# A change to a kernel

A Trainium2 kernel in raw Bass. Each change is traced through the code before it is run; then its result is given, and at the end why.

## The inputs

From the reference program:

~~~python
D_MODEL = 1024
BATCH = 1
SEQ = 4096
DEPTH = 1
POOL_WIDTH = 256
POOL_GROUPS = 4
POOL_WINDOWS = (2, 4, 8, 16)
CONV_WIDTH = 256
CONV_KERNEL = 31
HEAD_DIM = 64
N_Q_HEADS = 8
N_KV_HEADS = 2
Q_PER_KV = N_Q_HEADS // N_KV_HEADS
ATTN_WIDTH = N_Q_HEADS * HEAD_DIM
KV_WIDTH = N_KV_HEADS * HEAD_DIM
WINDOW = 128
BLOCK = 128
D_MIX = POOL_WIDTH + CONV_WIDTH + ATTN_WIDTH
D_IN = 2 * POOL_WIDTH + 3 * CONV_WIDTH + 2 * ATTN_WIDTH + 2 * KV_WIDTH
EPS = 1e-6
kernel_name = "hybrid_pool_conv_swa_block"
_drawn_inputs = setup_inputs
def setup_inputs(seed: int = 0) -> dict:
    key = jax.random.key(seed)
    ks = jax.random.split(key, 14)
    f32 = jnp.float32
    gw = POOL_WIDTH // POOL_GROUPS
    x = jax.random.normal(ks[0], (BATCH, SEQ, D_MODEL), f32)
    ln_g = 1.0 + 0.05 * jax.random.normal(ks[1], (DEPTH, D_MODEL), f32)
    w_in = jax.random.normal(ks[2], (DEPTH, D_MODEL, D_IN), f32) * D_MODEL ** -0.5
    pool_w = jax.random.normal(ks[3], (DEPTH, POOL_GROUPS, gw, gw), f32) * gw ** -0.5
    pool_scale = 0.5 + 0.05 * jax.random.normal(ks[4], (DEPTH, POOL_WIDTH), f32)
    conv_dw = jax.random.normal(ks[5], (DEPTH, CONV_KERNEL, CONV_WIDTH), f32) * CONV_KERNEL ** -0.5
    conv_b = 0.02 * jax.random.normal(ks[6], (DEPTH, CONV_WIDTH), f32)
    conv_ln_g = 1.0 + 0.05 * jax.random.normal(ks[7], (DEPTH, CONV_WIDTH), f32)
    conv_ln_b = 0.02 * jax.random.normal(ks[8], (DEPTH, CONV_WIDTH), f32)
    conv_pw = jax.random.normal(ks[9], (DEPTH, CONV_WIDTH, CONV_WIDTH), f32) * CONV_WIDTH ** -0.5
    attn_sinks = 0.5 * jax.random.normal(ks[10], (DEPTH, N_Q_HEADS), f32)
    w_out = jax.random.normal(ks[11], (DEPTH, D_MIX, D_MODEL), f32) * D_MIX ** -0.5
    final_g = 1.0 + 0.05 * jax.random.normal(ks[12], (D_MODEL,), f32)
    return {"x": x, "ln_g": ln_g, "w_in": w_in, "pool_w": pool_w, "pool_scale": pool_scale,
            "conv_dw": conv_dw, "conv_b": conv_b, "conv_ln_g": conv_ln_g, "conv_ln_b": conv_ln_b,
            "conv_pw": conv_pw, "attn_sinks": attn_sinks, "w_out": w_out, "final_g": final_g}
def setup_inputs(seed=0):
    import zlib
    import numpy as np
    out = dict(_drawn_inputs(seed))
    spreads = {}
    factors = {'ln_g': 2.748,
     'pool_scale': 4.61,
     'conv_b': 8.0,
     'conv_ln_g': 5.353,
     'conv_ln_b': 31.468,
     'attn_sinks': 18.457}
    for name, (base, spread) in spreads.items():
        noise = np.random.default_rng([zlib.crc32(name.encode()), seed]).standard_normal(out[name].shape)
        drawn = base * np.exp(spread * noise) if base else spread * noise
        out[name] = __import__('jax').numpy.asarray(drawn.astype(out[name].dtype))
    for name, factor in factors.items():
        out[name] = (out[name] * factor).astype(out[name].dtype)
    return out
~~~

## The kernel

This version passes the check below. Parts that the changes do not touch are left out, as marked.

~~~python
from contextlib import ExitStack
import concourse.bass as bass
from concourse import mybir
F32 = mybir.dt.float32
F32R = mybir.dt.float32r
ALU = mybir.AluOpType
ACT = mybir.ActivationFunctionType
P = 128
D = 1024
S = 4096
KT = D // P
TB = 512
NB = S // TB
SUB = TB // P
POOL_W = 256
CONV_W = 256
TAPS = 31
HEADS = 8
# ... lines 19 to 23 left out
EPS = 1e-6
MASKED = -1e30
# ... lines 26 to 31 stand in the diff
COL_CA = COL_GP + POOL_W
COL_CB = COL_CA + CONV_W
COL_GC = COL_CB + CONV_W
COL_Q = COL_GC + CONV_W
# ... lines 36 to 39 left out
def need(engine, sem, count):
    if not isinstance(count, int) or count > 0:
        engine.wait_ge(sem, count)
class Carrier:
    def __init__(self, nc, ctx, name):
        self.nc = nc
        self.cell = ctx.enter_context(nc.sbuf_tensor(name, [P, 2], F32))
        self.ready = ctx.enter_context(nc.semaphore(name + "_ready"))
# ... lines 48 to 50 left out
    def dve_wait(self, dve, sem, count):
        dve.wait_ge(sem, count)
        if not isinstance(count, int):
            self.nc.vector.tensor_copy(self.cell[:, 0:1], self.cell[:, 1:2])
    def pool_wait(self, pool, sem, count):
        pool.wait_ge(sem, count)
        if not isinstance(count, int):
            self.nc.gpsimd.tensor_tensor(self.cell[:, 0:1], self.cell[:, 1:2], self.cell[:, 1:2], ALU.add)
def identity(nc, pool, ident, sem):
    nc.gpsimd.memset(ident[:], 0.0).then_inc(sem, 1)
    pool.wait_ge(sem, 1)
# ... lines 62 to 69 stand in the diff
        self.squares = sb("squares", [P, D])
        self.sumsq = sb("sumsq", [P, SUB])
        self.meansq = sb("meansq", [P, SUB])
        self.rstd = sb("rstd", [P, SUB])
        self.neg_half = sb("neg_half", [P, SUB])
        self.gain = sb("gain", [P, KT])
# ... lines 76 to 82 stand in the diff
        self.half_ready = sem("half_ready")
        self.squared = sem("x_squared")
        self.rstd_steps = sem("rstd_steps")
        self.scaled = sem("x_scaled")
        self.turned = sem("x_turned")
        self.hi_done = sem("xT_hi_done")
        self.lo_done = sem("xT_lo_done")
    def load(self, sp, n):
        need(sp, self.turned, KT * n)
        for s in range(SUB):
            sp.dma_start(self.xs[:, s, :], self.x[0, bass.ds(n * TB + s * P, P), :]).then_inc(self.loaded[s], 16)
    def load_gain(self, sp):
        with self.nc.allow_non_contiguous_dma(reason="1024 values, once"):
            sp.dma_start(self.gain[:], self.ln_g[0].rearrange("(k p) -> p k", p=P)).then_inc(self.gain_loaded, 16)
    def square(self, act, n):
        for s in range(SUB):
            act.wait_ge(self.loaded[s], 16 * n + 16)
            if not isinstance(n, int) or n > 0 or s > 0:
                act.wait_ge(self.squared, SUB * n + s)
            self.nc.scalar.activation(self.squares[:], self.xs[:, s, :], ACT.Square,
                                      accum_out=self.sumsq[:, s:s + 1]).then_inc(self.squared, 1)
# ... lines 104 to 108 left out
    def scale(self, pool, n):
        nc = self.nc
        self.carrier.pool_wait(pool, self.squared, SUB * n + SUB)
        nc.gpsimd.tensor_scalar(self.meansq[:], self.sumsq[:], 1.0 / D, EPS, ALU.mult, ALU.add).then_inc(self.rstd_steps, 1)
# ... lines 113 to 115 left out
        for s in range(SUB):
            nc.gpsimd.tensor_scalar(self.xs[:, s, :], self.xs[:, s, :], self.rstd[:, s:s + 1], 1.0,
                                    ALU.mult, ALU.mult).then_inc(self.scaled, 1)
    def transpose(self, pe, n, k):
        if k == 0:
# ... lines 121 to 141 stand in the diff
    nc.tensor.matmul(out, w_hi, x_hi, start=first, stop=False)
    nc.tensor.matmul(out, w_lo, x_hi, start=False, stop=False)
    return nc.tensor.matmul(out, w_hi, x_lo, start=False, stop=last)
class Weights:
    def __init__(self, nc, ctx, w_in, cols, stage, tag):
        self.nc, self.w_in, self.cols, self.stage = nc, w_in, cols, stage
        n = len(cols)
        self.hi = ctx.enter_context(nc.sbuf_tensor(tag + "w_hi", [P, n, KT, CHUNK], F32R))
        self.lo = ctx.enter_context(nc.sbuf_tensor(tag + "w_lo", [P, n, KT, CHUNK], F32R))
        sem = lambda name: ctx.enter_context(nc.semaphore(tag + name))
        self.loaded = [sem("w_loaded0"), sem("w_loaded1")]
        self.hi_done = sem("w_hi_done")
        self.lo_done = sem("w_lo_done")
    def load(self, sp, c):
# ... lines 156 to 158 left out
        for half, first in enumerate(firsts):
            sp.dma_start(self.stage[c % 2][:, :, half * P:(half + 1) * P],
                         self.w_in[0, :, first:first + P].rearrange("(k p) c -> p k c", p=P)).then_inc(self.loaded[c % 2], 16)
# ... lines 162 to 168 left out
    def split_hi(self, act, c):
        act.wait_ge(self.loaded[c % 2], 32 * (c // 2) + 32)
        for staged, hi in self.parts(c, self.hi):
            last = self.nc.scalar.activation(hi, staged, ACT.Copy)
        last.then_inc(self.hi_done, 1)
    def split_lo(self, dve, c):
        dve.wait_ge(self.hi_done, c + 1)
        for (staged, lo), (_, hi) in zip(self.parts(c, self.lo), self.parts(c, self.hi)):
            last = self.nc.vector.tensor_tensor(lo, staged, hi.bitcast(F32), ALU.subtract)
        last.then_inc(self.lo_done, 1)
def attention_phase(nc, x, ln_g, w_in, attn_sinks, y_scratch):
    ctx = ExitStack()
    with ctx:
        sb = lambda name, shape, dt=F32: ctx.enter_context(nc.sbuf_tensor("a_" + name, shape, dt))
# ... lines 183 to 189 stand in the diff
        q = sb("q", [P, GROUP, TB])
        k = sb("k", [P, P + TB])
# ... lines 192 to 197 left out
        bias = sb("bias", [P, HEADS, 2 * P])
# ... lines 199 to 203 left out
        sinkexp = sb("sinkexp", [P, 2, HEADS])
        rowsum = sb("rowsum", [P, 2, HEADS])
# ... lines 206 to 213 stand in the diff
        bias_ready = sem("bias_ready")
        bias_step = sem("bias_step")
        proj_full = sem("proj_full")
        proj_free = [sem("proj_free0"), sem("proj_free1")]
# ... lines 218 to 235 left out
        SLOT = {name: p for p, name in enumerate(
# ... lines 237 to 240 left out
        def filled(n, p):
            return USES * n + p + (1 if early(n, p) else 0)
        def earlier(n, p):
            return USES // 2 * n + p // 2 - (0 if p % 2 or early(n, p) else 1)
# ... lines 245 to 248 left out
        def _(sp):
# ... lines 250 to 252 left out
            sp.dma_start(sinks[:], attn_sinks[0:1, :].to_broadcast([P, HEADS])).then_inc(sinks_loaded, 16)
# ... lines 254 to 267 left out
        def _(pool):
# ... lines 269 to 277 left out
            def alibi(lo, hi, steps):
# ... lines 279 to 281 left out
                last.then_inc(bias_step, 1)
                pool.wait_ge(bias_step, steps + 1)
                part = bias[:, :, lo:hi]
                nc.gpsimd.affine_select(out=part, in_=part, compare_op=ALU.is_ge, fill=MASKED, base=P - lo,
                                        pattern=[[0, HEADS], [-1, hi - lo]], channel_multiplier=1).then_inc(bias_step, 1)
# ... lines 287 to 394 left out
        def _(dve):
# ... lines 396 to 429 left out
            def output(n, j, at):
# ... lines 431 to 433 left out
                nc.vector.tensor_copy(y[:, :, j * P:(j + 1) * P],
                                      proj[at[1] % 2][:].rearrange("p (t c) -> p t c", t=GROUP)).then_inc(proj_free[at[1] % 2], 1)
# ... lines 436 to 458 left out
        def _(pe):
            def weight(name):
                c, half = (0, "kv".index(name)) if name in "kv" else (1 + 2 * (name[0] == "g") + int(name[1]) // 2, int(name[1]) % 2)
                return lambda part, kk: part[:, c, kk, half * P:(half + 1) * P]
            def project(n, name, between=None):
                p = slot(name)
                wt = weight(name)
                need(pe, proj_free[p % 2], earlier(n, p))
                if isinstance(n, int) and n == 0:
                    pe.wait_ge(w.lo_done, {"k": 1, "v": 1, "q": 3, "g": 5}[name[0]])
                for kk in range(KT):
                    if name == "k":
                        pe.wait_ge(st.lo_done, KT * n + kk + 1)
                    last = split3(nc, proj[p % 2][:], wt(w.hi, kk), wt(w.lo, kk), st.hi[:, kk, :], st.lo[:, kk, :],
                                  kk == 0, kk == KT - 1)
                    if between and kk < KT - 1:
                        between(kk)
                last.then_inc(proj_full, 1)
            def scores(n, j):
                m = 4 * n + j
                for kv in range(KV):
                    rows = slice(kv * HD, (kv + 1) * HD)
                    need(pe, score_taken, 2 * (m - 1) + kv + 1)
                    for t in range(GROUP):
                        h = kv * GROUP + t
                        last = nc.tensor.matmul(score[h // 2][:, h % 2, :], q[rows, t, j * P:(j + 1) * P],
                                                k[rows, j * P:(j + 2) * P], start=True, stop=True)
                    last.then_inc(score_full, 1)
            def turn_probs(m, j, kv):
                for kt in range(2):
# ... lines 489 to 491 left out
                    for t in range(GROUP):
                        last = nc.tensor.transpose(st.turn[kt][:, t * P:(t + 1) * P],
                                                   probs[:, j % 2, kv * GROUP + t, kt * P:(kt + 1) * P], st.ident[:])
                    last.then_inc(p_turned, 1)
            def attend(m, j, at):
                p = at[1]
                need(pe, proj_free[p % 2], earlier(*at))
                pe.wait_ge(pT_act, 2 * m + 2)
                pe.wait_ge(pT_dve, 2 * m + 2)
                for kt in range(2):
                    for kv in range(KV):
                        rows = slice(kv * HD, (kv + 1) * HD)
                        last = nc.tensor.matmul(proj[p % 2][rows, :], v[:, j + kt, rows], pT[:, kt, kv, :],
                                                start=(kt == 0), stop=(kt == 1))
# ... lines 506 to 514 stand in the diff
                    project(n, "v", lambda kk: turn_probs(4 * n - 1, 3, kk // 3 - 1) if kk in (3, 6) else None)
                    attend(4 * n - 1, 3, (n, slot("o3")))
                project(n, "q0")
                need(pe, score_taken, 8 * n)
                pe.wait_ge(proj_free[1], earlier(n, slot("v")) + 1)
                for s in range(SUB):
                    last = nc.tensor.transpose(score[0][:].rearrange("p a b -> p (a b)")[:, s * P:(s + 1) * P],
                                               vT[:, s * P:(s + 1) * P], st.ident[:])
                last.then_inc(v_turned, 1)
                for t in range(1, GROUP):
                    project(n, f"q{t}")
                pe.wait_ge(v_ready, n + 1)
                for name in ("q2", "q3"):
                    pe.wait_ge(proj_free[slot(name) % 2], earlier(n, slot(name)) + 1)
                for j in range(SUB):
# ... lines 530 to 532 left out
                    else:
                        m = 4 * n + j - 1
                        project(n, f"g{j}", lambda kk: turn_probs(m, j - 1, kk // 3 - 1) if kk in (3, 6) else None)
# ... lines 536 to 542 left out
def mixer_phase(nc, x, ln_g, w_in, pool_w, pool_scale, conv_dw, conv_b, conv_ln_g, conv_ln_b, conv_pw, y_scratch):
    ctx = ExitStack()
    with ctx:
        sb = lambda name, shape, dt=F32: ctx.enter_context(nc.sbuf_tensor("m_" + name, shape, dt))
# ... lines 547 to 553 stand in the diff
        sig = sb("sig", [P, 2, TB])
        h = sb("h", [P, 2, PAD + TB])
        conv = sb("conv", [P, 2, TB])
        taps = sb("taps", [P, 2, TAPS])
        conv_bias = sb("conv_bias", [P, 2])
        ln_gain = sb("ln_gain", [P, 2])
        ln_bias = sb("ln_bias", [P, 2])
        stats = sb("stats", [P, SUB, 6])
# ... lines 562 to 567 stand in the diff
        u = sb("u", [P, 2, HALO + TB])
        sums = sb("sums", [P, 2, 2, HALO + TB])
        diff = sb("diff", [P, 2, TB])
# ... lines 571 to 595 stand in the diff
        stats_done = sem("stats_done")
        meanvar_done = sem("meanvar_done")
        rstd_step = sem("rstd_step")
        z_done = sem("z_done")
        z_turned = sem("z_turned")
        hs_done = sem("hs_done")
# ... lines 602 to 611 stand in the diff
        def filled(n, p):
            return USES * n + p + 1 - (0 if early(n, p) else 2)
        def earlier(n, p):
            return USES // 2 * n + p // 2 - (0 if early(n, p) else 1)
        block = ctx.enter_context(nc.Block())
        @block.sync
        def _(sp):
# ... lines 619 to 621 left out
            w.load(sp, 1)
            with nc.allow_non_contiguous_dma(reason="per-channel constants, once"):
# ... lines 624 to 665 stand in the diff
            st.prepare(pool, carrier)
            st.scale(pool, 0)
            def window_sums(n):
                pool.wait_ge(proj_free[0], earlier(n, SLOT["u0"]) + 1)
                pool.wait_ge(proj_free[1], earlier(n, SLOT["u1"]) + 1)
                step = 4 * n
                for i in range(2):
                    cur, width = u[:, i, :], 1
                    for level in range(2 * (i + 1)):
                        dst = sums[:, i, level % 2, :]
                        add = nc.gpsimd.tensor_tensor(dst[:, 2 * width:], cur[:, 2 * width:], cur[:, width:HALO + TB - width],
                                                      ALU.add)
                        cur, width = dst, 2 * width
                        if level < 2 * i + 1:
                            add.then_inc(pool_step, 1)
                            step += 1
                            pool.wait_ge(pool_step, step)
                    add.then_inc(sums_done, 1)
            def window_diffs(n):
                for i in range(2):
                    pool.wait_ge(means_done, 2 * n + i + 1)
                    if isinstance(n, int) and n == 0:
                        nc.gpsimd.tensor_tensor(diff[:, i, 0:HALO], diff[:, i, 0:HALO], widen[:, i, :],
                                                ALU.mult).then_inc(widen_ready, 1)
                        pool.wait_ge(widen_ready, 2 + i)
                    nc.gpsimd.tensor_tensor(diff[:, i, :], diff[:, i, :], u[:, i, HALO:], ALU.subtract).then_inc(diff_done, 1)
# ... lines 692 to 713 stand in the diff
            for c in range(5):
                w.split_hi(act, c)
            act.wait_ge(small_loaded, SMALL)
            def from_proj(n, name, out, func, scale=1.0):
# ... lines 718 to 728 stand in the diff
                    for g in (2 * i, 2 * i + 1):
                        half = slice(g % 2 * 64, g % 2 * 64 + 64)
                        last = nc.scalar.activation(diff[half, i, :], sums[half, i, g % 2, HALO:], ACT.Copy,
                                                    scale=1.0 / POOL_WINDOWS[g])
                    last.then_inc(means_done, 1)
            def body(n, more):
# ... lines 735 to 742 stand in the diff
                else:
                    act.wait_ge(diff_done, 2 * n)
                    nc.scalar.activation(u[:, :, 0:HALO], u[:, :, TB:], ACT.Copy).then_inc(u_halo, 1)
                    act.wait_ge(u_halo, n)
# ... lines 747 to 765 stand in the diff
            carrier.prepare(dve)
            nc.vector.memset(h[:, :, 0:PAD], 0.0).then_inc(halo_zero, 1)
            nc.vector.memset(u[:, :, 0:HALO], 0.0).then_inc(halo_zero, 1)
            for c in range(5):
# ... lines 770 to 775 stand in the diff
                nc.vector.tensor_scalar(count[half, g // 2, :], count[half, g // 2, :], 1.0 / window, 1.0, ALU.mult,
# ... lines 777 to 779 left out
            dve.wait_ge(taps_ready, 1)
# ... lines 781 to 806 stand in the diff
                    nc.vector.bn_stats(stats[:, s, :], tok[s // 2][:, s % 2, :]).then_inc(stats_done, 1)
# ... lines 808 to 862 stand in the diff
                p, c = SLOT[name], CHUNK_OF[name[:-1]]
                cols = slice(int(name[-1]) * P, int(name[-1]) * P + P)
                need(pe, proj_free[p % 2], earlier(n, p))
                if isinstance(n, int) and n == 0:
                    pe.wait_ge(w.lo_done, c + 1)
                for kk in range(KT):
                    if name == "cb0":
                        pe.wait_ge(st.lo_done, KT * n + kk + 1)
                    last = split3(nc, proj[p % 2][:], w.hi[:, c, kk, cols], w.lo[:, c, kk, cols], st.hi[:, kk, :],
                                  st.lo[:, kk, :], kk == 0, kk == KT - 1)
                    if between:
                        between(kk)
                last.then_inc(proj_full, 1)
            def turn_conv(n):
                for i in range(2):
                    pe.wait_ge(tap_done[i], TAPS * n + TAPS)
                for b in range(2):
                    for s in (2 * b, 2 * b + 1):
                        for i in range(2):
                            last = nc.tensor.transpose(tok[b][:, s % 2, i * P:(i + 1) * P],
                                                       conv[:, i, s * P:(s + 1) * P], st.ident[:])
                    last.then_inc(conv_turned, 1)
            def turn_z(n):
                pe.wait_ge(z_done, SUB * n + SUB)
                for i in range(2):
                    for s in range(SUB):
                        last = nc.tensor.transpose(feat[i][:, s * P:(s + 1) * P], z[:, s, i * P:(i + 1) * P], st.ident[:])
                    last.then_inc(z_turned, 1)
            def pointwise(n, at):
                pe.wait_ge(hs_done, 2 * n + 2)
                for o in range(2):
                    p = at[1] + o
                    need(pe, proj_free[p % 2], earlier(at[0], p))
                    for i in range(2):
# ... lines 897 to 921 stand in the diff
                else:
# ... lines 923 to 929 stand in the diff
            turn_conv(NB - 1)
            turn_z(NB - 1)
            pointwise(NB - 1, (NB, 0))
def output_phase(nc, x, w_out, final_g, y_scratch, out):
    ctx = ExitStack()
    with ctx:
        sb = lambda name, shape, dt=F32: ctx.enter_context(nc.sbuf_tensor("o_" + name, shape, dt))
        sem = lambda name: ctx.enter_context(nc.semaphore("o_" + name))
        pool_carrier = Carrier(nc, ctx, "o_pool_carrier")
        w_hi = sb("w_hi", [P, KT, D], F32R)
        w_lo = sb("w_lo", [P, KT, D], F32R)
        stage = sb("stage", [P, 2, D])
        y = sb("y", [P, KT, TB])
# ... lines 943 to 952 left out
        acc = [ctx.enter_context(nc.psum_tensor(f"o_acc{b}", [P, TB], F32)) for b in range(4)]
# ... lines 954 to 965 left out
        rstd_step = sem("rstd_step")
# ... lines 967 to 970 left out
        def _(sp):
# ... lines 972 to 974 left out
            def load_w(k):
                need(sp, w_lo_done, k - 1)
                dst = stage[:, k % 2, :]
                if k < Y_ATTN:
                    sp.dma_start(dst, w_out[0, k * P:(k + 1) * P, :]).then_inc(w_loaded[k % 2], 16)
                else:
                    for half in range(2):
                        row = POOL_W + CONV_W + (half * GROUP + k - Y_ATTN) * HD
                        sp.dma_start(dst[half * HD:(half + 1) * HD], w_out[0, row:row + HD, :]).then_inc(w_loaded[k % 2], 16)
# ... lines 984 to 988 left out
            sp.dma_start(gain[:], final_g.rearrange("(a d) -> a d", a=1).to_broadcast([P, D])).then_inc(gain_loaded, 16)
# ... lines 990 to 1138 left out
~~~

## The check

Each version is built for the chip and then run in the instruction-level simulator with its race detector on. The run must end, and the outputs must be finite and agree with the reference within bounds. A version can fail by a data race, a semaphore race, a deadlock, NaN or inf, wrong values, a read of memory that it has not written, or a refusal by the build. The simulator fills memory that was never written with NaN and refuses most reads of bytes that still belong to an earlier tile.

## Change 1, to the kernel above

~~~diff
--- before.py
+++ after.py
@@ -26,6 +26,7 @@
 CHUNK = 256
 POOL_WINDOWS = (2, 4, 8, 16)
 HALO = 16
+TURNS = 4
 PAD = TAPS - 1
 COL_U = 0
 COL_GP = COL_U + POOL_W
@@ -62,8 +63,8 @@
     nc.gpsimd.affine_select(out=ident[:], in_=ident[:], compare_op=ALU.not_equal, fill=1.0,
                             base=0, pattern=[[-1, P]], channel_multiplier=1).then_inc(sem, 1)
 class XStage:
-    def __init__(self, nc, ctx, x, ln_g, tag):
-        self.nc, self.x, self.ln_g = nc, x, ln_g
+    def __init__(self, nc, ctx, x, ln_g, turn, tag):
+        self.nc, self.x, self.ln_g, self.turn = nc, x, ln_g, turn
         sb = lambda name, shape, dt=F32: ctx.enter_context(nc.sbuf_tensor(tag + name, shape, dt))
         sem = lambda name: ctx.enter_context(nc.semaphore(tag + name))
         self.xs = sb("xs", [P, SUB, D])
@@ -76,7 +77,6 @@
         self.ident = sb("ident", [P, P])
         self.hi = sb("xT_hi", [P, KT, TB], F32R)
         self.lo = sb("xT_lo", [P, KT, TB], F32R)
-        self.turn = [ctx.enter_context(nc.psum_tensor(f"{tag}turn{b}", [P, TB], F32)) for b in range(2)]
         self.loaded = [sem(f"x_loaded{s}") for s in range(SUB)]
         self.gain_loaded = sem("gain_loaded")
         self.ident_ready = sem("ident_ready")
@@ -121,21 +121,21 @@
             pe.wait_ge(self.scaled, SUB * n + SUB)
             if isinstance(n, int) and n == 0:
                 pe.wait_ge(self.ident_ready, 2)
-        if k >= 2:
-            pe.wait_ge(self.lo_done, KT * n + k - 1)
+        if k >= TURNS:
+            pe.wait_ge(self.lo_done, KT * n + k - TURNS + 1)
         for s in range(SUB):
-            last = self.nc.tensor.transpose(self.turn[k % 2][:, s * P:(s + 1) * P],
+            last = self.nc.tensor.transpose(self.turn[k % TURNS][:, s * P:(s + 1) * P],
                                             self.xs[:, s, k * P:(k + 1) * P], self.ident[:])
         last.then_inc(self.turned, 1)
     def split_hi(self, act, n, k):
         if isinstance(n, int) and n == 0 and k == 0:
             act.wait_ge(self.gain_loaded, 16)
         act.wait_ge(self.turned, KT * n + k + 1)
-        self.nc.scalar.activation(self.hi[:, k, :], self.turn[k % 2][:], ACT.Copy,
+        self.nc.scalar.activation(self.hi[:, k, :], self.turn[k % TURNS][:], ACT.Copy,
                                   scale=self.gain[:, k:k + 1]).then_inc(self.hi_done, 1)
     def split_lo(self, dve, n, k):
         dve.wait_ge(self.hi_done, KT * n + k + 1)
-        self.nc.vector.scalar_tensor_tensor(out=self.lo[:, k, :], in0=self.turn[k % 2][:],
+        self.nc.vector.scalar_tensor_tensor(out=self.lo[:, k, :], in0=self.turn[k % TURNS][:],
                                             scalar=self.gain[:, k:k + 1], in1=self.hi[:, k, :].bitcast(F32),
                                             op0=ALU.mult, op1=ALU.subtract).then_inc(self.lo_done, 1)
 def split3(nc, out, w_hi, w_lo, x_hi, x_lo, first, last):
@@ -183,7 +183,11 @@
         sem = lambda name: ctx.enter_context(nc.semaphore("a_" + name))
         pool_carrier = Carrier(nc, ctx, "a_pool_carrier")
         dve_carrier = Carrier(nc, ctx, "a_dve_carrier")
-        st = XStage(nc, ctx, x, ln_g, "a_")
+        bank = lambda name, shape: ctx.enter_context(nc.psum_tensor("a_" + name, shape, F32))
+        proj = [bank(f"proj{b}", [P, TB]) for b in range(2)]
+        score = [bank(f"score{b}", [P, 2, 2 * P]) for b in range(4)]
+        turn = [bank(f"turn{b}", [P, TB]) for b in range(2)]
+        st = XStage(nc, ctx, x, ln_g, turn + [score[b].rearrange("p a b -> p (a b)") for b in (2, 3)], "a_")
         probs = sb("probs", [P, 2, HEADS, 2 * P])
         stage = [probs[:, b].rearrange("p h j -> p (h j)").rearrange("p (k c) -> p k c", k=KT) for b in range(2)]
         w = Weights(nc, ctx, w_in, [COL_K, (COL_Q, 0), (COL_Q, 1), (COL_GA, 0), (COL_GA, 1)], stage, "a_")
@@ -206,8 +210,6 @@
         denom = sb("denom", [P, 2, HEADS])
         inv = sb("inv", [P, 2, HEADS])
         neg_one = sb("neg_one", [P, HEADS])
-        proj = [ctx.enter_context(nc.psum_tensor(f"a_proj{b}", [P, TB], F32)) for b in range(2)]
-        score = [ctx.enter_context(nc.psum_tensor(f"a_score{b}", [P, 2, 2 * P], F32)) for b in range(4)]
         consts = sem("consts")
         halo_zero = sem("halo_zero")
         sinks_loaded = sem("sinks_loaded")
@@ -506,9 +508,9 @@
                 last.then_inc(proj_full, 1)
             def body(n):
                 first = isinstance(n, int) and n == 0
-                st.transpose(pe, n, 0)
-                st.transpose(pe, n, 1)
-                project(n, "k", lambda kk: st.transpose(pe, n, kk + 2) if kk + 2 < KT else None)
+                for kk in range(TURNS):
+                    st.transpose(pe, n, kk)
+                project(n, "k", lambda kk: st.transpose(pe, n, kk + TURNS) if kk + TURNS < KT else None)
                 if first:
                     project(n, "v")
                 else:
@@ -547,7 +549,11 @@
         sem = lambda name: ctx.enter_context(nc.semaphore("m_" + name))
         pool_carrier = Carrier(nc, ctx, "m_pool_carrier")
         dve_carrier = Carrier(nc, ctx, "m_dve_carrier")
-        st = XStage(nc, ctx, x, ln_g, "m_")
+        bank = lambda name, shape: ctx.enter_context(nc.psum_tensor("m_" + name, shape, F32))
+        proj = [bank(f"proj{b}", [P, TB]) for b in range(2)]
+        tok = [bank(f"tok{b}", [P, 2, CONV_W]) for b in range(2)]
+        feat = [bank(f"feat{b}", [P, TB]) for b in range(2)]
+        st = XStage(nc, ctx, x, ln_g, [bank(f"turn{b}", [P, TB]) for b in range(2)] + feat, "m_")
         stage_buf = sb("stage", [P, 2, KT, CHUNK])
         w = Weights(nc, ctx, w_in, [COL_CB, COL_CA, COL_U, COL_GP, COL_GC], [stage_buf[:, 0], stage_buf[:, 1]], "m_")
         CHUNK_OF = {"cb": 0, "ca": 1, "u": 2, "gp": 3, "gc": 4}
@@ -562,6 +568,8 @@
         meanvar = sb("meanvar", [P, SUB, 2])
         var_eps = sb("var_eps", [P, SUB])
         ln_rstd = sb("ln_rstd", [P, SUB])
+        neg_mean = sb("neg_mean", [P, SUB])
+        ln_shift = sb("ln_shift", [P, SUB])
         z = sb("z", [P, SUB, CONV_W])
         hs = sb("hs", [P, 2, TB])
         pw = sb("pw", [P, 2, CONV_W])
@@ -571,25 +579,24 @@
         count = sb("count", [P, 2, HALO])
         widen = sb("widen", [P, 2, HALO])
         pool_lhs = sb("pool_lhs", [P, 2, P])
-        pscale = sb("pscale", [P, 2])
+        pscale = sb("pscale", [P, 2, P])
+        pool_map = sb("pool_map", [P, 2, P])
         gate_p = sb("gate_p", [P, 2, TB])
         gate_c = sb("gate_c", [P, 2, TB])
         y_pool = sb("y_pool", [P, 2, TB])
         y_conv = sb("y_conv", [P, 2, TB])
-        proj = [ctx.enter_context(nc.psum_tensor(f"m_proj{b}", [P, TB], F32)) for b in range(2)]
-        tok = [ctx.enter_context(nc.psum_tensor(f"m_tok{b}", [P, 2, CONV_W], F32)) for b in range(2)]
-        feat = [ctx.enter_context(nc.psum_tensor(f"m_feat{b}", [P, TB], F32)) for b in range(2)]
         small_loaded = sem("small_loaded")
         pool_w_zero = sem("pool_w_zero")
         halo_zero = sem("halo_zero")
         taps_ready = sem("taps_ready")
+        pool_lhs_ready = sem("pool_lhs_ready")
         count_step = sem("count_step")
         widen_ready = sem("widen_ready")
         sums_done = sem("sums_done")
         means_done = sem("means_done")
         proj_full = sem("proj_full")
         proj_free = [sem("proj_free0"), sem("proj_free1")]
-        h_halo = sem("h_halo")
+        h_halo = [sem("h_halo0"), sem("h_halo1")]
         h_ready = sem("h_ready")
         tap_done = [sem("tap_done0"), sem("tap_done1")]
         conv_turned = sem("conv_turned")
@@ -602,10 +609,12 @@
         u_halo = sem("u_halo")
         pool_step = sem("pool_step")
         diff_done = sem("diff_done")
+        y_pool_done = sem("y_pool_done")
+        y_conv_done = sem("y_conv_done")
         y_pool_stored = sem("y_pool_stored")
         y_conv_stored = sem("y_conv_stored")
         SLOT = {name: p for p, name in enumerate(
-            ["cb0", "cb1", "ca0", "ca1", "u0", "u1", "pw0", "pw1", "gp0", "gp1", "gc0", "gc1", "po0", "po1"])}
+            ["cb0", "ca0", "cb1", "ca1", "u0", "u1", "pw0", "pw1", "gp0", "gp1", "gc0", "gc1", "po0", "po1"])}
         USES = len(SLOT)
         def early(n, p):
             return isinstance(n, int) and n == 0 and p < SLOT["pw0"]
@@ -624,42 +633,41 @@
                 for i in range(2):
                     cols = slice(i * P, (i + 1) * P)
                     sp.dma_start(taps[:, i, :], conv_dw[0, :, cols].rearrange("j p -> p j")).then_inc(small_loaded, 16)
-                    for dst, src in ((conv_bias, conv_b), (ln_gain, conv_ln_g), (ln_bias, conv_ln_b), (pscale, pool_scale)):
+                    for dst, src in ((conv_bias, conv_b), (ln_gain, conv_ln_g), (ln_bias, conv_ln_b)):
                         sp.dma_start(dst[:, i:i + 1], src[0, cols].rearrange("(p a) -> p a", a=1)).then_inc(small_loaded, 16)
             sp.dma_start(pw[:], conv_pw[0].rearrange("(i p) d -> p i d", p=P)).then_inc(small_loaded, 16)
+            sp.dma_start(pscale.rearrange("p i d -> p (i d)"), pool_scale[0:1, :].to_broadcast([P, 2 * P])).then_inc(small_loaded, 16)
             sp.wait_ge(pool_w_zero, 1)
             for g in range(4):
                 half = slice(g % 2 * 64, g % 2 * 64 + 64)
-                sp.dma_start(pool_lhs[half, g // 2, half], pool_w[0, g]).then_inc(small_loaded, 16)
+                sp.dma_start(pool_map[half, g // 2, half], pool_w[0, g]).then_inc(small_loaded, 16)
             for c in range(2, 5):
                 w.load(sp, c)
             def store_pool(n):
-                sp.wait_ge(proj_free[0], earlier(n, SLOT["po0"]) + 1)
-                sp.wait_ge(proj_free[1], earlier(n, SLOT["po1"]) + 1)
+                sp.wait_ge(y_pool_done, 2 * n + 2)
                 sp.dma_start(y_scratch[Y_POOL:Y_POOL + 2, :, bass.ds(n * TB, TB)].rearrange("t p c -> p t c"),
                              y_pool[:]).then_inc(y_pool_stored, 16)
-            def store_conv(n, at):
-                sp.wait_ge(proj_free[0], earlier(at[0], at[1]) + 1)
-                sp.wait_ge(proj_free[1], earlier(at[0], at[1] + 1) + 1)
+            def store_conv(n):
+                sp.wait_ge(y_conv_done, 2 * n + 2)
                 sp.dma_start(y_scratch[Y_CONV:Y_CONV + 2, :, bass.ds(n * TB, TB)].rearrange("t p c -> p t c"),
                              y_conv[:]).then_inc(y_conv_stored, 16)
             st.load(sp, 1)
             store_pool(0)
             with sp.Fori(1, NB - 1) as n:
                 st.load(sp, n + 1)
-                store_conv(n - 1, (n, SLOT["pw0"]))
+                store_conv(n - 1)
                 store_pool(n)
-            store_conv(NB - 2, (NB - 1, SLOT["pw0"]))
+            store_conv(NB - 2)
             store_pool(NB - 1)
-            store_conv(NB - 1, (NB, 0))
+            store_conv(NB - 1)
             sp.wait_ge(y_pool_stored, 16 * NB)
             sp.wait_ge(y_conv_stored, 16 * NB)
-        SMALL = 16 * (2 * 5 + 1 + 4)
+        SMALL = 16 * (2 * 4 + 1 + 1 + 4)
         @block.gpsimd
         def _(pool):
             carrier = pool_carrier
             carrier.prepare(pool)
-            nc.gpsimd.memset(pool_lhs[:], 0.0).then_inc(pool_w_zero, 1)
+            nc.gpsimd.memset(pool_map[:], 0.0).then_inc(pool_w_zero, 1)
             for i in range(2):
                 nc.gpsimd.iota(count[:, i, :], pattern=[[1, HALO]], base=1, channel_multiplier=0,
                                allow_small_or_imprecise_dtypes=True).then_inc(count_step, 1)
@@ -692,22 +700,37 @@
             def layer_norm_rstd(n):
                 carrier.pool_wait(pool, meanvar_done, SUB * n + SUB)
                 nc.gpsimd.tensor_scalar(var_eps[:], meanvar[:, :, 1], EPS, 1.0, ALU.add, ALU.mult).then_inc(rstd_step, 1)
-                pool.wait_ge(rstd_step, 2 * n + 1)
+                nc.gpsimd.tensor_scalar(neg_mean[:], meanvar[:, :, 0], -1.0, 1.0, ALU.mult, ALU.mult).then_inc(rstd_step, 1)
+                pool.wait_ge(rstd_step, 4 * n + 2)
                 nc.gpsimd.tensor_tensor(ln_rstd[:], var_eps[:], st.neg_half[:], ALU.pow).then_inc(rstd_step, 1)
+                pool.wait_ge(rstd_step, 4 * n + 3)
+                nc.gpsimd.tensor_tensor(ln_shift[:], neg_mean[:], ln_rstd[:], ALU.mult).then_inc(rstd_step, 1)
+            def gate_conv(n, at):
+                for i in range(2):
+                    pool.wait_ge(proj_free[i], earlier(at[0], at[1] + i) + 1)
+                    nc.gpsimd.tensor_tensor(y_conv[:, i, :], y_conv[:, i, :], gate_c[:, i, :], ALU.mult).then_inc(y_conv_done, 1)
+            def gate_pool(n):
+                for i in range(2):
+                    pool.wait_ge(proj_free[i], earlier(n, SLOT[f"po{i}"]) + 1)
+                    nc.gpsimd.tensor_tensor(y_pool[:, i, :], y_pool[:, i, :], gate_p[:, i, :], ALU.mult).then_inc(y_pool_done, 1)
             def body(n, more):
                 if isinstance(n, int) and n == 0:
                     pool.wait_ge(widen_ready, 1)
                 else:
                     layer_norm_rstd(n - 1)
-                window_sums(n)
-                window_diffs(n)
                 if more:
                     st.scale(pool, n + 1)
+                window_sums(n)
+                if not isinstance(n, int) or n > 0:
+                    gate_conv(n - 1, (n, SLOT["pw0"]))
+                window_diffs(n)
+                gate_pool(n)
             body(0, True)
             with pool.Fori(1, NB - 1) as n:
                 body(n, True)
             body(NB - 1, False)
             layer_norm_rstd(NB - 1)
+            gate_conv(NB - 1, (NB, 0))
         @block.scalar
         def _(act):
             st.square(act, 0)
@@ -718,11 +741,22 @@
                 p = SLOT[name]
                 act.wait_ge(proj_full, filled(n, p))
                 nc.scalar.activation(out, proj[p % 2][:], func, scale=scale).then_inc(proj_free[p % 2], 1)
+            def layer_norm_apply(n):
+                act.wait_ge(rstd_step, 4 * n + 4)
+                for s in range(SUB):
+                    nc.scalar.activation(z[:, s, :], tok[s // 2][:, s % 2, :], ACT.Identity, scale=ln_rstd[:, s:s + 1],
+                                         bias=ln_shift[:, s:s + 1]).then_inc(z_done, 1)
             def norm_silu(n):
                 for i in range(2):
                     act.wait_ge(z_turned, 2 * n + i + 1)
                     nc.scalar.activation(hs[:, i, :], feat[i][:], ACT.Silu, scale=ln_gain[:, i:i + 1],
                                          bias=ln_bias[:, i:i + 1]).then_inc(hs_done, 1)
+            def copy_conv(n, at):
+                need(act, y_conv_stored, 16 * n)
+                for i in range(2):
+                    p = at[1] + i
+                    act.wait_ge(proj_full, filled(at[0], p))
+                    nc.scalar.activation(y_conv[:, i, :], proj[p % 2][:], ACT.Copy).then_inc(proj_free[p % 2], 1)
             def window_means(n):
                 for i in range(2):
                     act.wait_ge(sums_done, 2 * n + i + 1)
@@ -735,8 +769,14 @@
                 first = isinstance(n, int) and n == 0
                 for kk in range(KT):
                     st.split_hi(act, n, kk)
-                for i in range(2):
-                    from_proj(n, f"cb{i}", sig[:, i, :], ACT.Tanh, 0.5)
+                from_proj(n, "cb0", sig[:, 0, :], ACT.Tanh, 0.5)
+                if not first:
+                    layer_norm_apply(n - 1)
+                from_proj(n, "cb1", sig[:, 1, :], ACT.Tanh, 0.5)
+                if more:
+                    st.square(act, n + 1)
+                if not first:
+                    norm_silu(n - 1)
                 act.wait_ge(proj_full, filled(n, SLOT["u0"]))
                 if first:
                     act.wait_ge(halo_zero, 2)
@@ -747,19 +787,27 @@
                 for i in range(2):
                     from_proj(n, f"u{i}", u[:, i, HALO:], ACT.Copy)
                 if not first:
-                    norm_silu(n - 1)
-                for i in range(2):
-                    from_proj(n, f"gp{i}", gate_p[:, i, :], ACT.Silu)
+                    copy_conv(n - 1, (n, SLOT["pw0"]))
+                    act.wait_ge(y_pool_done, 2 * n)
+                from_proj(n, "gp0", gate_p[:, 0, :], ACT.Silu)
                 window_means(n)
+                from_proj(n, "gp1", gate_p[:, 1, :], ACT.Silu)
+                if not first:
+                    act.wait_ge(y_conv_done, 2 * n)
                 for i in range(2):
                     from_proj(n, f"gc{i}", gate_c[:, i, :], ACT.Silu)
-                if more:
-                    st.square(act, n + 1)
+                need(act, y_pool_stored, 16 * n)
+                for i in range(2):
+                    p = SLOT[f"po{i}"]
+                    act.wait_ge(proj_full, filled(n, p))
+                    nc.scalar.activation(y_pool[:, i, :], proj[p % 2][:], ACT.Copy).then_inc(proj_free[p % 2], 1)
             body(0, True)
             with act.Fori(1, NB - 1) as n:
                 body(n, True)
             body(NB - 1, False)
+            layer_norm_apply(NB - 1)
             norm_silu(NB - 1)
+            copy_conv(NB - 1, (NB, 0))
         @block.vector
         def _(dve):
             carrier = dve_carrier
@@ -770,6 +818,7 @@
                 w.split_lo(dve, c)
             dve.wait_ge(small_loaded, SMALL)
             nc.vector.tensor_scalar(taps[:], taps[:], 0.5, None, ALU.mult).then_inc(taps_ready, 1)
+            nc.vector.tensor_tensor(pool_lhs[:], pool_map[:], pscale[:], ALU.mult).then_inc(pool_lhs_ready, 1)
             dve.wait_ge(count_step, 2)
             for g, window in enumerate(POOL_WINDOWS):
                 half = slice(g % 2 * 64, g % 2 * 64 + 64)
@@ -781,26 +830,24 @@
             dve.wait_ge(halo_zero, 2)
             def glu(n, i):
                 p = SLOT[f"ca{i}"]
-                if i == 0 and not (isinstance(n, int) and n == 0):
-                    for c in range(2):
-                        dve.wait_ge(tap_done[c], TAPS * n)
-                    nc.vector.tensor_copy(h[:, :, 0:PAD], h[:, :, TB:]).then_inc(h_halo, 1)
-                    dve.wait_ge(h_halo, n)
+                if not (isinstance(n, int) and n == 0):
+                    dve.wait_ge(tap_done[i], TAPS * n)
+                    nc.vector.tensor_copy(h[:, i, 0:PAD], h[:, i, TB:]).then_inc(h_halo[i], 1)
+                    dve.wait_ge(h_halo[i], n)
                 dve.wait_ge(proj_full, filled(n, p))
                 nc.vector.scalar_tensor_tensor(out=h[:, i, PAD:], in0=sig[:, i, :], scalar=1.0, in1=proj[p % 2][:],
                                                op0=ALU.add, op1=ALU.mult).then_inc(proj_free[p % 2], 1)
-            def tap(n, j):
-                for i in range(2):
-                    if j == 0:
-                        p = SLOT[f"ca{i}"]
-                        dve.wait_ge(proj_free[p % 2], earlier(n, p) + 1)
-                        need(dve, conv_turned, 2 * n)
-                        nc.vector.tensor_scalar(conv[:, i, :], h[:, i, 0:TB], taps[:, i, 0:1], conv_bias[:, i:i + 1],
-                                                ALU.mult, ALU.add).then_inc(tap_done[i], 1)
-                    else:
-                        dve.wait_ge(tap_done[i], TAPS * n + j)
-                        nc.vector.scalar_tensor_tensor(out=conv[:, i, :], in0=h[:, i, j:j + TB], scalar=taps[:, i, j:j + 1],
-                                                       in1=conv[:, i, :], op0=ALU.mult, op1=ALU.add).then_inc(tap_done[i], 1)
+            def tap(n, i, j):
+                if j == 0:
+                    p = SLOT[f"ca{i}"]
+                    dve.wait_ge(proj_free[p % 2], earlier(n, p) + 1)
+                    need(dve, conv_turned, 2 * n)
+                    nc.vector.tensor_scalar(conv[:, i, :], h[:, i, 0:TB], taps[:, i, 0:1], conv_bias[:, i:i + 1],
+                                            ALU.mult, ALU.add).then_inc(tap_done[i], 1)
+                else:
+                    dve.wait_ge(tap_done[i], TAPS * n + j)
+                    nc.vector.scalar_tensor_tensor(out=conv[:, i, :], in0=h[:, i, j:j + TB], scalar=taps[:, i, j:j + 1],
+                                                   in1=conv[:, i, :], op0=ALU.mult, op1=ALU.add).then_inc(tap_done[i], 1)
             def layer_norm_stats(n):
                 for s in range(SUB):
                     dve.wait_ge(conv_turned, 2 * n + s // 2 + 1)
@@ -808,55 +855,34 @@
                 carrier.dve_wait(dve, stats_done, SUB * n + SUB)
                 for s in range(SUB):
                     nc.vector.bn_aggr(meanvar[:, s, :], stats[:, s, :]).then_inc(meanvar_done, 1)
-            def layer_norm_apply(n):
-                dve.wait_ge(rstd_step, 2 * n + 2)
-                for s in range(SUB):
-                    nc.vector.tensor_scalar(z[:, s, :], tok[s // 2][:, s % 2, :], meanvar[:, s, 0:1], ln_rstd[:, s:s + 1],
-                                            ALU.subtract, ALU.mult).then_inc(z_done, 1)
-            def conv_output(n, at):
-                for i in range(2):
-                    p = at[1] + i
-                    dve.wait_ge(proj_full, filled(at[0], p))
-                    if i == 0:
-                        need(dve, y_conv_stored, 16 * n)
-                    nc.vector.tensor_tensor(y_conv[:, i, :], proj[p % 2][:], gate_c[:, i, :], ALU.mult).then_inc(proj_free[p % 2], 1)
-            def pool_output(n):
-                for i in range(2):
-                    p = SLOT[f"po{i}"]
-                    dve.wait_ge(proj_full, filled(n, p))
-                    if i == 0:
-                        need(dve, y_pool_stored, 16 * n)
-                    nc.vector.scalar_tensor_tensor(out=y_pool[:, i, :], in0=proj[p % 2][:], scalar=pscale[:, i:i + 1],
-                                                   in1=gate_p[:, i, :], op0=ALU.mult, op1=ALU.mult).then_inc(proj_free[p % 2], 1)
-            BEFORE_PW, BEFORE_PO = 8, 26
+            LEAD, LEFT, BESIDE_LO = 12, 10, 4
+            ORDER = [(0, j) for j in range(LEAD)]
+            for j in range(LEAD, TAPS):
+                ORDER += [(0, j), (1, j - LEAD)]
+            ORDER += [(1, j) for j in range(TAPS - LEAD, TAPS)]
+            RUN = len(ORDER) - LEFT
+            def some_taps(n, lo, hi):
+                for i, j in ORDER[lo:hi]:
+                    tap(n, i, j)
             def body(n):
                 first = isinstance(n, int) and n == 0
-                left = TAPS - BEFORE_PO
                 for kk in range(KT):
                     st.split_lo(dve, n, kk)
-                    if not first and kk < left:
-                        tap(n - 1, BEFORE_PO + kk)
+                    if not first and kk < BESIDE_LO:
+                        some_taps(n - 1, RUN + kk, RUN + kk + 1)
+                if not first:
+                    some_taps(n - 1, RUN + BESIDE_LO, len(ORDER))
+                glu(n, 0)
                 if not first:
                     layer_norm_stats(n - 1)
-                glu(n, 0)
-                if not first:
-                    layer_norm_apply(n - 1)
+                some_taps(n, 0, LEAD)
                 glu(n, 1)
-                for j in range(BEFORE_PW):
-                    tap(n, j)
-                if not first:
-                    conv_output(n - 1, (n, SLOT["pw0"]))
-                for j in range(BEFORE_PW, BEFORE_PO):
-                    tap(n, j)
-                pool_output(n)
+                some_taps(n, LEAD, RUN)
             body(0)
             with dve.Fori(1, NB) as n:
                 body(n)
-            for j in range(BEFORE_PO, TAPS):
-                tap(NB - 1, j)
+            some_taps(NB - 1, RUN, len(ORDER))
             layer_norm_stats(NB - 1)
-            layer_norm_apply(NB - 1)
-            conv_output(NB - 1, (NB, 0))
         @block.tensor
         def _(pe):
             def project(n, name, between=None):
@@ -897,25 +923,27 @@
                         last = nc.tensor.matmul(proj[p % 2][:], pw[:, i, o * P:(o + 1) * P], hs[:, i, :],
                                                 start=(i == 0), stop=(i == 1))
                     last.then_inc(proj_full, 1)
-            def pool_map(n):
+            def map_pool(n):
                 pe.wait_ge(diff_done, 2 * n + 2)
+                if isinstance(n, int) and n == 0:
+                    pe.wait_ge(pool_lhs_ready, 1)
                 for i in range(2):
                     p = SLOT[f"po{i}"]
                     need(pe, proj_free[p % 2], earlier(n, p))
                     nc.tensor.matmul(proj[p % 2][:], pool_lhs[:, i, :], diff[:, i, :], start=True, stop=True).then_inc(proj_full, 1)
             def body(n):
                 first = isinstance(n, int) and n == 0
-                st.transpose(pe, n, 0)
-                st.transpose(pe, n, 1)
-                project(n, "cb0", lambda kk: st.transpose(pe, n, kk + 2) if kk + 2 < KT else None)
-                project(n, "cb1")
+                for kk in range(TURNS):
+                    st.transpose(pe, n, kk)
+                project(n, "cb0", lambda kk: st.transpose(pe, n, kk + TURNS) if kk + TURNS < KT else None)
+                project(n, "ca0")
                 if not first:
                     turn_conv(n - 1)
-                project(n, "ca0")
+                project(n, "cb1")
                 project(n, "ca1")
-                project(n, "u0")
                 if not first:
                     turn_z(n - 1)
+                project(n, "u0")
                 project(n, "u1")
                 if first:
                     pe.wait_ge(small_loaded, SMALL)
@@ -923,7 +951,7 @@
                     pointwise(n - 1, (n, SLOT["pw0"]))
                 for name in ("gp0", "gp1", "gc0", "gc1"):
                     project(n, name)
-                pool_map(n)
+                map_pool(n)
             body(0)
             with pe.Fori(1, NB) as n:
                 body(n)
~~~

### Trace

1. Hunks in order.
- `TURNS = 4`; `XStage` takes `turn` from its caller; `transpose`, `split_hi` and `split_lo` index `k % TURNS`, and the wait is `k >= TURNS` on `lo_done`.
- Attention: PSUM is 2 `proj`, 4 `score` and 2 `turn` banks; turn slots 2 and 3 are views of `score[2]` and `score[3]`. Four transposes now lead each body.
- Mixer: PSUM is 2 `proj`, 2 `tok`, 2 `feat` and 2 `turn`; turn slots 2 and 3 are `feat`.
- New buffers `neg_mean`, `ln_shift`, `pool_map`, and a wider `pscale`; new semaphores `pool_lhs_ready`, `y_pool_done`, `y_conv_done`; `h_halo` becomes a pair.
- `SLOT` order changes from cb0, cb1, ca0, ca1 to cb0, ca0, cb1, ca1.
- Sync: `pscale` is broadcast, pool weights go to `pool_map`, stores wait on the `y_*_done` semaphores.
- GpSimd: `layer_norm_rstd` makes four increments; `gate_conv` and `gate_pool` are added.
- ScalarE: `layer_norm_apply`, `copy_conv` and the pool-output copy are added, and calls are reordered.
- VectorE: `glu` is per half, taps follow `ORDER`, the output functions go.
- TensorE: projection order cb0, ca0, cb1, ca1; `turn_z` moves ahead of u0.

2. Bank counts: attention 2+4+2 = 8, mixer 2+2+2+2 = 8. Each is 512 fp32, one 2 KiB bank, and the total matches the 8 banks the Trainium skill gives per partition.

3. Small loads: 2 taps, 6 constants, 1 `pw`, 1 `pscale`, 4 pool weights, so 14 DMAs and 224. `SMALL = 16 * (2 * 4 + 1 + 1 + 4)` is 224. The product `pool_lhs = pool_map * pscale` scales output column i*128+d, which is the matmul's output channel. `pool_map` zeros are ordered by `pool_w_zero`, then the DMAs, then `small_loaded`.

4. Slot arithmetic. Block 0 has 12 uses, without pw. `filled(1, 0)` = 14+0+1-2 = 13, the thirteenth use. `earlier(1, 0)` = 7+0-1 = 6; bank 0 in block 0 has cb0, cb1, u0, gp0, gc0 and po0, which is 6. `earlier(0, 8)` = 3 matches cb0, cb1 and u0. The numbers agree with the new order.

5. Do the `feat` aliases collide in the mixer? Block n's transposes k = 2, 3 have no `lo_done` wait. The last use of `feat` was `turn_z(n-2)`, read in block n-1 by `norm_silu`, which increments `hs_done`. TensorE passed `pe.wait_ge(hs_done, 2 * n + 2)` in `pointwise` inside block n-1, before these transposes. The later `turn_z(n-1)` follows cb0, whose kk = 7 waits for `lo_done` 8n+8. Both directions are covered.

6. Do the `score` aliases collide in attention? Block n's transposes k = 2, 3 write `score[2]` and `score[3]`, last filled by `scores(n-1, 3)`. The printed `need(pe, score_taken, 8 * n)` comes only after q0. Whether an earlier wait implies those reads depends on the VectorE and ScalarE softmax bodies, which are left out, so this remains undecided.

7. The slot swap changes which producers each projection waits for. `glu(n, 0)` reads `sig[:, 0, :]`, written on ScalarE by `from_proj(n, "cb0", sig[:, 0, :], ACT.Tanh, 0.5)`. That activation signals only `proj_free[0]`, since cb0 has p = 0. In the old order ca0 had p = 2 on the same bank, so `need(pe, proj_free[p % 2], earlier(n, p))` made TensorE wait for cb0's activation before writing ca0. VectorE's `dve.wait_ge(proj_full, filled(n, p))` therefore implied that `sig` was written.

8. Does the new order keep that implication? Now ca0 has p = 1. In block 0, `earlier(0, 1)` is 0, so `need` emits no wait; ca0's matmuls need `w.lo_done` ≥ 2 and nothing from ScalarE's cb0 activation. VectorE waits for `filled(0, 1)` = 2, and those two increments come from cb0 and ca0 on TensorE. Nothing in that chain contains the Tanh's completion.

9. Could another VectorE wait cover it? Before `glu(0, 0)` VectorE ran `split_lo` with `hi_done` up to 8. Those increments belong to `split_hi`, which ScalarE issues before the cb0 Tanh, so they say nothing of the later instruction. The halo branch is skipped at n = 0. `glu` has no wait on `proj_free[0]`. The read of `sig[:, 0, :]` at n = 0 is unordered with its write.

10. In a middle trip n = 3, ca0 waits for `proj_free[1]` ≥ 20, all increments of block 2. `glu(3, 0)` waits for `tap_done[0]` ≥ 93, `h_halo[0]` ≥ 3 and `proj_full` ≥ 42. None follows block 3's cb0 Tanh. `turn_conv` stands after ca0 and waits only for taps. The last trip n = 7 has the same shape.

11. The second half: cb1 is p = 2 on bank 0 and ca1 is p = 3 on bank 1. ca1 waits for `proj_free[1]` = ca0's release; being issued after cb1, it also follows cb0's Tanh. cb1's own Tanh into `sig[:, 1, :]` is released through `proj_free[0]`, which only u0 awaits, after ca1. `glu(n, 1)` waits for ca1's `proj_full` and reads `sig[:, 1, :]` with the same missing link.

12. Is the order implied by time? ca0 takes 24 matmuls of 512 columns, so the Tanh would often be finished and the values right. The Trainium skill states that engines run in parallel and synchronize only through semaphores, so duration supplies no order.

13. Remaining places. `layer_norm_rstd` counts 4n+2, 4n+3, 4n+4 match its four increments. The shift −mean·rstd through Identity equals the old subtract and multiply. `gate_conv` waits on the copies through `proj_free`, and stores wait on 2n+2. `gate_p` reuse waits on `y_pool_done` 2n and `gate_c` on `y_conv_done` 2n. `ORDER` has 62 entries and RUN is 52; the leftovers 52..61 all run. GpSimd's new operands are all SBUF.

14. Weighing: the `sig` read without any wait on ScalarE's Tanh is certain in every block, beginning at block 0 of the mixer; the attention alias is only possible. No wait loop closed on itself in the printed lines. The race detector should report the unordered write and read of `sig`, while the values themselves would likely be right.

Verdict before the run: it fails with a data race (chance of passing: 6 in 100).

### Result

The version failed with a data race.

~~~text
RaceCondition: Single-core race (core 0)
READ(m_sig) without proper synchronization with prior op WRITE(m_sig) which is Activation instruction #609, but this READ is only synchronized with Activation instructions through #608.
Prior Instruction I-2760 : ACT Activation wait:S[m_proj_full]>=1 out=[dt.float32@m_sig_set:[[1024, 128], [1, 512]]] in=[dt.float32@m_proj0_set:[[512, 128], [1, 512]], 0, 0.5, 0] func=ActivationFunctionType.Tanh  update:S[m_proj_free0]++1
Current Instruction I-3083 : DVE TensorScalarPtr wait:S[m_proj_full]>=2 out=[dt.float32@m_h_set+30:[[1084, 128], [1, 512]]] in=[dt.float32@m_sig_set:[[1024, 128], [1, 512]], 1, dt.float32@m_proj1_set:[[512, 128], [1, 512]]] op0=AluOpType.add reverse0=False op1=AluOpType.mult reverse1=False apply_transpose=False is_tensor_scalar_addr=False is_scalar_tensor_tensor=True is_tensor_tensor_scan=False negate_second_output=False  update:S[m_proj_free1]++1
~~~

## Trying a fix

Steps 7 to 9 found this: I-2760 is cb0's Tanh (#609) releasing only `m_proj_free0`, and I-3083 is `glu(0, 0)`, behind `m_proj_full` 2. Step 11's `sig[:, 1, :]` has the same gap. `glu` must wait for each half's own cb release.

~~~diff
--- before.py
+++ after.py
@@ -836,4 +836,6 @@
                     dve.wait_ge(h_halo[i], n)
                 dve.wait_ge(proj_full, filled(n, p))
+                gate = SLOT[f"cb{i}"]
+                dve.wait_ge(proj_free[gate % 2], earlier(n, gate) + 1)
                 nc.vector.scalar_tensor_tensor(out=h[:, i, PAD:], in0=sig[:, i, :], scalar=1.0, in1=proj[p % 2][:],
                                                op0=ALU.add, op1=ALU.mult).then_inc(proj_free[p % 2], 1)
~~~

In block 0 the waits ask `proj_free[0]` for 1 and 2, the Tanh releases of cb0 and cb1; later blocks follow `earlier`. The next increment on that bank follows the counted one. cb1's Tanh stands behind `layer_norm_apply(n - 1)`, whose statistics VectorE issues before `glu(n, 1)`, so no cycle closes. A second fault may hide in the later mixer, while the attention alias likely holds, since the run reached the mixer. Chance of passing: 87 in 100.

The patched version passed the check.

The run confirms that waiting for each half's cb release clears the reported race and that no wait loop closes; the patched version was not run on a chip. It cures the fault. It gives up only the unsafe overlap of `glu` with the Tanh whose result it reads, and the change's slot order stays. The wait for cb1 was not tested alone, so no run proves that half's need.

## Why change 1 failed

The deciding rule is the Trainium skill's architecture page: engines run in parallel and synchronize only through semaphores. Before the change ca0 had p = 2, on cb0's bank, and TensorE's bank-reuse wait carried the Tanh's completion through `proj_full` to VectorE. A chip is exposed too, since nothing stops `glu` reading old `sig` bytes; how often it would is not run.

The trace in hindsight. Steps 7 to 9 decided it, and they hold.

Step 11's second race, `sig[:, 1, :]` in `glu(n, 1)`, is not in the message. The code supports it, and the patch's `gate = SLOT[f"cb{i}"]` covers it, so the patched version does not have it.

Step 6 rested on left-out softmax lines. The patch leaves attention alone and the patched version passed the check, so the checker finds no race on the `score` aliases.

To carry over. When a change reorders the slots of shared PSUM banks, list every SBUF read whose producer was ordered only because a bank-reuse wait sat between them. Once producer and consumer use different banks, each such read needs a wait of its own unless another chain of waits still orders it after the write.
